# Adaptive-norm attention layers followed by a product-key routed expert layer

A Trainium2 kernel in raw Bass, and a series of changes to it. Each change is traced through the code, then its result is given.

After the attention layers, the kernel evaluates 128 blocks of 128 experts for 256 tokens. For each block SP loads `u` into a slot of `raw_all`, Activation copies out a high part, Pool subtracts to get a low part, PE multiplies into `zbank`, and Activation writes the gelu into `mat`, or into `zpast` for the tokens whose gates `mat` already holds. Blocks below `FIRST_Z` run while Vector does the top-16 routing in arena scratch; most of the rest alternate with 64 token groups whose one-hot gate products are multiplied into `mat`. The `v` blocks are then split in the same way, with Vector in place of Pool, and contracted with `mat` into four PSUM banks, followed by a gated residual and a final norm. Semaphores that start at 2 and count one per block, so that block b stands at b + 3, order the engines.

## The inputs

The reference program's inputs, by name, type and shape:

~~~text
x: float32 [1, 256, 1024]
c: float32 [1, 1024]
positions: int32 [1, 256]
norm_g: float32 [2, 1024]
ada_w: float32 [2, 1024, 3072]
ada_b: float32 [2, 3072]
nsa_w_in: float32 [1, 1024, 3632]
nsa_w_out: float32 [1, 1024, 1024]
nsa_q_norm: float32 [1, 64]
nsa_k_norm: float32 [1, 3, 64]
nsa_cmp_pe: float32 [1, 2, 32, 64]
nsa_cmp_w1: float32 [1, 2, 2048, 256]
nsa_cmp_b1: float32 [1, 2, 256]
nsa_cmp_w2: float32 [1, 2, 256, 64]
nsa_gate_b: float32 [1, 48]
moba_w_in: float32 [1, 1024, 2560]
moba_w_out: float32 [1, 1024, 1024]
moba_q_norm: float32 [1, 64]
moba_k_norm: float32 [1, 64]
c_2: float32 [1, 1024]
w_ada_2: float32 [1, 1024, 6144]
b_ada_2: float32 [1, 6144]
norm1_g_2: float32 [1, 1024]
w_in_2: float32 [1, 1024, 2304]
sink_a_2: float32 [1, 8]
t5_table_2: float32 [32, 8]
rpb_b_2: float32 [1, 8, 15, 31]
out_norm_a_2: float32 [1, 512]
out_norm_b_2: float32 [1, 512]
w_out_2: float32 [1, 1024, 1024]
norm2_g_2: float32 [1, 1024]
w_query_2: float32 [1, 1024, 2048]
sub_keys_2: float32 [1, 8, 2, 128, 128]
u_experts_2: float32 [1, 16384, 1024]
v_experts_2: float32 [1, 16384, 1024]
final_g_2: float32 [1024]
~~~

## The kernel

This version passes the check below. Parts that the changes do not touch are left out, as marked.

~~~python
from contextlib import ExitStack
import numpy as np
import concourse.bass as bass
from concourse import mybir
F32 = mybir.dt.float32
F32R = mybir.dt.float32r
I32 = mybir.dt.int32
U32 = mybir.dt.uint32
ALU = mybir.AluOpType
ACT = mybir.ActivationFunctionType
AX = mybir.AxisListType.X
P = 128
S = 256
NT = S // P
D = 1024
DC = D // P
HD = 64
NH = 16
NKV = 4
GQA = NH // NKV
ROT = HD // 4
HALF = ROT // 2
THETA = 500000.0
EPS = 1e-6
CMP_LEN, CMP_STRIDE = 32, 16
NCMP = (S - CMP_LEN) // CMP_STRIDE + 1
CPAD = 32
CMP_HID = 4 * HD
NPAIR = CMP_LEN * HD // P
NEG = -1e30
FLOOR = -1e29
WT = 512
RING = 3
ARENA = 32768
TOK = 4
FIRST_Z = 48
LEAD = 2
TAIL_Z = 4
HA, HB = 8, 8
KVA = 2
PH, PK, PTOP = 8, 128, 16
BLK = 4
COLS = [("c", 8), ("c_2", 8), ("norm_g", 16), ("ada_b", 48), ("b_ada_2", 48), ("norm1_g_2", 8), ("norm2_g_2", 8),
        ("out_norm_a_2", 4), ("out_norm_b_2", 4), ("nsa_cmp_b1", 4)]
ROWS = [("nsa_q_norm", HD), ("nsa_k_norm", 3 * HD), ("moba_q_norm", HD), ("moba_k_norm", HD), ("nsa_gate_b", 3 * NH),
        ("sink_a_2", HA)]
def offsets(table):
    at, out = 0, {}
    for name, n in table:
        out[name] = (at, at + n)
        at += n
    return out, at
COL_AT, NCOL = offsets(COLS)
ROW_AT, NROW = offsets(ROWS)
class Line:
    def __init__(self, nc, stack, eng, name):
        self.eng, self.sem, self.count, self.seen = eng, stack.enter_context(nc.semaphore(name)), 0, {}
        self.name = name
    def need(self, *marks):
        for m in marks:
            if m is not None and self.seen.get(m[0].name, 0) < m[1]:
                self.eng.wait_ge(m[0], m[1])
                self.seen[m[0].name] = m[1]
    def did(self, inst):
        self.count += 1
        inst.then_inc(self.sem, 1)
        return (self.sem, self.count)
    def last(self):
        return (self.sem, self.count) if self.count else None
class Load:
    def __init__(self, nc, stack, name):
        self.sem, self.n = stack.enter_context(nc.semaphore(name)), 0
    def did(self, inst):
        self.n += 16
        inst.then_inc(self.sem, 16)
        return (self.sem, self.n)
class Bank:
    def __init__(self, tensor):
        self.t, self.free = tensor, None
def program(nc, a, dbg):
    with ExitStack() as st:
        build(nc, st, a, dbg)
def build(nc, st, a, dbg):
    V, A, G, T, Y = (Line(nc, st, e, n) for e, n in (
        (nc.vector, "vec"), (nc.scalar, "act"), (nc.gpsimd, "pool"), (nc.tensor, "pe"), (nc.sync, "sp")))
    ve, ac, po, pe, sy = nc.vector, nc.scalar, nc.gpsimd, nc.tensor, nc.sync
    def sb(name, shape, dt=F32):
        return st.enter_context(nc.sbuf_tensor(name, shape, dt))
    arena = sb("arena", [P, ARENA])
    top = [0]
    def carve(shape, stack, dt=F32):
        n = int(np.prod(shape[1:]))
        at = top[0]
        top[0] = at + n
        assert top[0] <= ARENA, (top[0], ARENA)
        stack.callback(top.__setitem__, 0, at)
        view = arena[0:shape[0], at:at + n]
        if dt != F32:
            view = view.bitcast(dt)
        names = "abcd"[:len(shape) - 1]
        if len(shape) == 2:
            return view
        return view.rearrange(f"p ({' '.join(names)}) -> p {' '.join(names)}", **dict(zip(names, shape[1:])))
    stores = []
    def load(dst, src, name, eng=None):
        return Load(nc, st, name).did((eng or sy).dma_start(dst, src))
    def meet(with_loads=False):
        marks = [e.last() for e in (V, A, G, T)]
        for e in (V, A, G, T) if not with_loads else (V, A, G, T, Y):
            e.need(*[m for m in marks if m is not None])
    banks = [Bank(st.enter_context(nc.psum_tensor(f"bank{i}", [P, 512], F32))) for i in range(8)]
    turn = {"proj": 0, "spare": 0}
    spare_pair = [2]
    def proj_bank():
        b = banks[turn["proj"] % 2]
        turn["proj"] += 1
        return b
    def spare_bank():
        b = banks[spare_pair[0] + turn["spare"] % 2]
        turn["spare"] += 1
        return b
    later = []
    def run_later():
        due = later[:]
        later.clear()
        for work in due:
            work()
# ... lines 128 to 146 left out
    st.callback(layers.close)
    raw_all = sb("raw", [P, 4, D])
    ring = [raw_all[:].rearrange("p a n -> p (a n)")] + [carve([P, DC * WT], layers) for i in range(RING - 1)]
    hT = carve([P, DC, S], layers)
    def col(name, lo=0, hi=None):
        s, e = COL_AT[name]
        return cols[:, s + lo:(e if hi is None else s + hi)]
    def row(name, lo=0, hi=None):
        s, e = ROW_AT[name]
        return rows[:, s + lo:(e if hi is None else s + hi)]
# ... lines 157 to 163 left out
    def stream(src, chunks, width):
        i = streamed[0] % RING
        streamed[0] += 1
        Y.need(slot_free[i])
        tile = ring[i][:, 0:chunks * width].rearrange("p (c n) -> p c n", c=chunks)
        return tile, slot_load[i].did(sy.dma_start(tile, src.rearrange("(c p) n -> p c n", p=P))), i
    m_z = G.did(po.memset(ident[:], 0.0))
    G.need(m_z)
    m_ident = G.did(po.affine_select(out=ident[:], in_=ident[:], compare_op=ALU.not_equal, fill=1.0, base=0,
                                     pattern=[[-1, P]], channel_multiplier=1))
    m_z = G.did(po.memset(causal[:], 0.0))
    m_p = G.did(po.memset(pow_half[:], -0.5))
    m_ones = G.did(po.memset(ones[:], 1.0))
    m_c0 = G.did(po.memset(cmp_mask[:], 0.0))
    G.need(m_z)
    m_causal = G.did(po.affine_select(out=causal[:, P:S], in_=causal[:, P:S], compare_op=ALU.is_ge, fill=NEG, base=0,
                                      pattern=[[-1, P]], channel_multiplier=1))
    G.need(m_c0)
    for t in range(NT):
        m = G.did(po.affine_select(out=cmp_mask[:, t, :], in_=cmp_mask[:, t, :], compare_op=ALU.is_ge, fill=NEG,
                                   base=t * P - (CMP_LEN - 1), pattern=[[-CMP_STRIDE, CPAD]], channel_multiplier=1))
    G.need(m)
    m_cmask = G.did(po.memset(cmp_mask[:, :, NCMP:CPAD], NEG))
    m_iota = G.did(po.iota(iota_k[:], [[1, P]], base=0, channel_multiplier=0, allow_small_or_imprecise_dtypes=True))
    m_pow = m_p
    freq = carve([P, HALF], layers)
    ang = carve([P, 4, NT + 1, HALF], layers)
    posf = carve([P, NT + 1], layers)
    for j in range(HALF):
        m_f = G.did(po.memset(freq[:, j:j + 1], float(np.float32(THETA) ** np.float32(-2.0 * j / ROT))))
    V.need(m_pos)
    m = V.did(ve.tensor_copy(posf[:], pos_i[:]))
# ... lines 196 to 216 left out
    pi32 = 3.1415925
    m = V.did(ve.tensor_scalar(ang[:, 0], ang[:, 0], pi32, -pi32, ALU.min, ALU.max))
    V.need(m)
    m = V.did(ve.scalar_tensor_tensor(out=ang[:, 2], in0=ang[:, 0], scalar=-1.0, in1=ang[:, 0], op0=ALU.mult,
# ... lines 221 to 238 left out
    CHUNKS = 4
# ... lines 240 to 245 left out
    def ask_chunks():
        while chunk_count["asked"] < min(len(chunk_order), chunk_count["used"] + CHUNKS):
            i, (l, j, c) = chunk_count["asked"] % CHUNKS, chunk_order[chunk_count["asked"]]
            src = a["ada_w"][l] if l < 2 else a["w_ada_2"]
            A.need(chunk_free[i])
            chunk_mark[i] = chunk_load[i].did(ac.dma_start(chunk_buf[i], src[c * P:(c + 1) * P, j * WT:(j + 1) * WT]))
            chunk_count["asked"] += 1
    def ada_steps(layer, j):
# ... lines 254 to 294 left out
        def sum_partitions():
# ... lines 296 to 305 left out
            else:
# ... lines 307 to 310 left out
                A.need(acc_read[k], gate_read[gate_of(layer, j)])
                b.free = A.did(ac.activation(gate_row[gate_of(layer, j)][:, half * 512:(half + 1) * 512], b.t[:], ACT.Copy))
            ada_mark[layer, j] = b.free
        later.append(sum_partitions)
    def gate_of(layer, j):
        return 1 if layer == 1 or j >= 6 else 0
# ... lines 317 to 321 left out
    FIRST = fillers[0:4]
    chunk_order = [(*f, c) for f in fillers[4:] if not isinstance(f, str) for c in range(DC)]
    ada_mark = {}
    current = []
    def trickle(n):
        while n > 0:
            if not current:
                if not fillers or isinstance(fillers[0], str):
                    return
                current.append(ada_steps(*fillers.pop(0)))
                next(current[0])
            if next(current[0], "end") == "end":
                current.clear()
            n -= 1
    def ensure(layer, js):
        while any((layer, j) not in ada_mark for j in js):
            trickle(DC)
            run_later()
        return [ada_mark[layer, j] for j in js]
    def row_rstd(dst, src, width, marks, scratch):
        V.need(*marks)
        m = V.did(ve.tensor_tensor_reduce(out=scratch, in0=src, in1=src, scale=1.0, scalar=0.0, op0=ALU.mult,
                                          op1=ALU.add, accum_out=dst))
        V.need(m)
        m = V.did(ve.tensor_scalar(dst, dst, 1.0 / width, EPS, ALU.mult, ALU.add))
        G.need(m, m_pow)
        return G.did(po.tensor_tensor(dst, dst, pow_half[:, 0:1], ALU.pow))
    def to_columns(src, marks, put):
        out = []
# ... lines 351 to 380 left out
        def normalised(t):
            V.need(row_rstd(stat[:, t:t + 1], x[:, t, :], D, [x_mark[t]], xn[t]))
            m_xn[t] = V.did(ve.tensor_scalar(xn[t], x[:, t, :], stat[:, t:t + 1], None, ALU.mult))
        def turn_over(t):
            h_mark[t] = to_columns(xn[t], [m_xn[t]], scaled_columns(t, mod_a, ada[layer][:, shift:shift + DC]))
        def begin():
            V.need(A.last(), G.last())
            normalised(0)
            V.need(*ensure(layer, range(shift // 4, shift // 4 + 4)))
            m_mod = V.did(ve.scalar_tensor_tensor(out=mod_a[:], in0=ada[layer][:, scale:scale + DC], scalar=1.0,
                                                  in1=norm, op0=ALU.add, op1=ALU.mult))
            V.need(m_mod)
            A.need(m_mod)
        def finish():
            h_mark[:] = [None] * NT
            turn_over(0)
            normalised(1)
            later.append(lambda: turn_over(1))
# ... lines 399 to 425 left out
    def head_norm(src, dst, n, g, tab, post, tmp, marks, g_heads=None):
# ... lines 427 to 434 left out
        G.need(m, m_pow)
        m = G.did(po.tensor_tensor(hn[0:np_, 0:n], hn[0:np_, 0:n], pow_half[0:np_, 0:n], ALU.pow))
        V.need(m)
        m_src = V.did(ve.tensor_tensor(d3, s3, hn[0:np_, 0:n].unsqueeze(2).broadcast_to([np_, n, HD]), ALU.mult))
# ... lines 439 to 444 left out
        s_hi = sind[0:np_, tab, HALF:ROT].unsqueeze(1).broadcast_to([np_, n, HALF])
        G.did(po.tensor_tensor(t3[:, :, ROT:ROT + HALF], d3[:, :, HALF:ROT], s_lo, ALU.mult))
        G.did(po.tensor_tensor(t3[:, :, ROT + HALF:2 * ROT], d3[:, :, 0:HALF], s_hi, ALU.mult))
        m = G.did(po.tensor_tensor(t3[:, :, 0:ROT], d3[:, :, 0:ROT], cc, ALU.mult))
        G.need(m)
        return m_src, G.did(po.tensor_tensor(d3[:, :, 0:ROT], t3[:, :, 0:ROT], t3[:, :, ROT:2 * ROT], ALU.add))
    def q_tile_use(qT, j, tab_g, bufs):
        def use(t, ps, m):
            qn, tmp = bufs[t]
            m_src, mq = head_norm(ps, qn[:], 8, tab_g, t, HD ** -0.5, tmp[:], [m])
            def turn_over():
                b = spare_bank()
                T.need(b.free, mq, m_ident)
                for i in range(4):
                    last = pe.transpose(b.t[:, i * P:(i + 1) * P], qn[:, i * P:(i + 1) * P], ident[:])
                A.need(T.did(last))
                b.free = A.did(ac.activation(qT[:, 4 * j:4 * j + 4, t * P:(t + 1) * P],
                                             b.t[:].rearrange("p (i n) -> p i n", i=4), ACT.Copy))
            later.append(turn_over)
            return m_src
# ... lines 465 to 476 left out
            def turn_over():
                b = spare_bank()
                T.need(b.free, mk, m_ident)
                for i in range(NKV):
                    last = pe.transpose(b.t[:, i * P:(i + 1) * P], dup[:, i * P:(i + 1) * P], ident[:])
                A.need(T.did(last))
                b.free = A.did(ac.activation(kT[:, :, t * P:(t + 1) * P], b.t[:].rearrange("p (i n) -> p i n", i=NKV),
                                             ACT.Copy))
# ... lines 485 to 493 left out
    def add_outputs(head, n, v_dims, probs):
        c, half = head // 2, slice(HD * (head % 2), HD * (head % 2) + HD)
        key = (6 + c // 4, head % 2)
        out = banks[key[0]].t[half, (c % 4) * P:(c % 4 + n) * P].rearrange("p (h q) -> p h q", q=P)
        inst = pe.matmul(out, v_dims, probs, start=key not in opened, stop=True, skip_group_check=True)
        opened.add(key)
        return inst
    def attend(heads, branches, q_of, bias_of, first_of, causal_keys, marks, begin, done, sink=None):
# ... lines 502 to 515 left out
        def of_heads(x, hs):
            return x[:, hs[0]:hs[-1] + 1:2]
# ... lines 518 to 545 left out
        def normalise(u):
            t, w, hs, (_, _, _, gate) = units[u]
            sc, rs = prob_scale[:, u % 2, 0:len(hs)], of_heads(rsum[:, t, :], hs)
            V.need(m_ex[u])
            if sink is not None and hs[-1] < sink.shape[1]:
                V.need(V.did(ve.tensor_tensor(rs, rs, of_heads(esink[:, t, :], hs), ALU.add)))
            if gate is None:
                V.need(V.did(ve.tensor_scalar(sc, rs, 1e-30, None, ALU.max)))
                V.need(V.did(ve.reciprocal(sc, sc)))
            else:
# ... lines 556 to 561 left out
        def turned(u):
            t, w, hs, _ = units[u]
            b = banks[4 + u % 2]
            T.need(b.free, m_nm[u])
            for i in range(len(hs) * w // P):
                last = pe.transpose(b.t[:, i * P:(i + 1) * P], soft["probs"][u % 3][:, i * P:(i + 1) * P], ident[:])
            m_tr[u] = T.did(last)
            soft_read["probs"][u % 3] = m_tr[u]
            A.need(m_tr[u], soft_read["probsT"][u % 2])
            b.free = m_cp[u] = A.did(ac.activation(soft["probsT"][u % 2][:], b.t[:], ACT.Copy))
        def outputs(u):
            t, w, hs, (_, v_of, v_group, _) = units[u]
# ... lines 574 to 603 left out
    def times_z(zT):
        def done(t, m):
            V.need(m)
            out = []
            for half in range(2):
                cs, ts = slice(4 * half, 4 * half + 4), slice(t * P, (t + 1) * P)
                out.append(V.did(ve.tensor_tensor(hT[:, cs, ts], banks[6 + half].t[:].rearrange("p (c q) -> p c q", c=4),
                                                  zT[:, cs, ts], ALU.mult)))
            oz_mark[t] = out
            return out
        return done
# ... lines 615 to 645 left out
    def z_cols(zT, j):
        def use(i, ps, m):
            A.need(m)
            return A.did(ac.activation(zT[:, 4 * j + i, :], ps, ACT.Silu))
        return use
    def causal_bias(h, t, w):
        return causal[:, P:S] if w == P else causal[:]
    with ExitStack() as s0:
# ... lines 654 to 678 left out
        m_w2 = load(w2[:], a["nsa_cmp_w2"].rearrange("i (c p) d -> p i c d", p=P), "ld_w2", ac)
        mz1 = G.did(po.memset(hid[:], 0.0))
        mz2 = G.did(po.memset(vbd[:], 0.0))
        def x2_use(i2):
            def use(blk, ps, m):
                V.need(m)
                for g2 in range(2):
                    src = ps[g2 * HD:(g2 + 1) * HD, :].rearrange("p (m u) -> p u m", u=2)
                    for par in range(2):
                        mm = V.did(ve.tensor_copy(x2[par * HD:(par + 1) * HD, 2 * blk + g2, :], src[:, par, :]))
                return mm
            return use
# ... lines 691 to 702 left out
        def cmp_hidden(i):
# ... lines 704 to 712 left out
            for hb in range(2):
                m = A.did(ac.activation(hid[:, hb, :, 0:NCMP],
                                        b.t[:, hb * 64:hb * 64 + NKV * NCMP].rearrange("p (g n) -> p g n", g=NKV),
                                        ACT.Gelu_apprx_tanh, bias=col("nsa_cmp_b1", 2 * i + hb, 2 * i + hb + 1)))
            b.free = hid_mark[0] = m
        cmp_mark = {}
        def cmp_outputs(i):
# ... lines 720 to 725 left out
            if i == 0:
                _, mk = head_norm(b.t[:, 0:HD], kc_n[:, 0:HD], 1, row("nsa_k_norm", 0, HD), NT, 1.0, kc_t[:], [m])
                b.free = mk
                G.need(mk)
                mk = G.did(po.tensor_copy(kc_n[:, HD:2 * HD], kc_n[:, 0:HD]))
                def turn_over():
                    b2 = spare_bank()
                    T.need(b2.free, mk, m_ident)
                    V.need(T.did(pe.transpose(b2.t[:, 0:P], kc_n[:], ident[:])))
                    b2.free = cmp_mark["k"] = V.did(ve.tensor_copy(kcT[:], b2.t[:, 0:P]))
# ... lines 736 to 741 left out
        def keys_values(i):
            lo = NH * HD + (2 + 2 * i) * NKV * HD
            project(w_in[:, lo:lo + WT], WT,
                    kv_tile_use(kTs[i], vs[i], row("nsa_k_norm", (i + 1) * HD, (i + 2) * HD), bufs))
        def queries(j):
            project(w_in[:, j * WT:(j + 1) * WT], WT, q_tile_use(qT, j, row("nsa_q_norm"), qbufs))
        lo = NH * HD + 6 * NKV * HD
        def gate_use(t, ps, m):
            V.need(m, m_rows, A.last())
            m_s = V.did(ve.tensor_tensor(gtmp[:], ps, row("nsa_gate_b"), ALU.add))
            A.need(m_s)
            A.did(ac.activation(gates[:, :, t, :], gtmp[:].rearrange("p (h b) -> p b h", b=3), ACT.Sigmoid))
            return m_s
# ... lines 755 to 772 left out
        def cmp_scores(t):
# ... lines 774 to 789 left out
            V.need(m)
            m = V.did(ve.tensor_reduce(red[:, 0, :], sm3, AX, ALU.max))
            V.need(m)
            m = V.did(ve.tensor_scalar(red[:, 0, :], red[:, 0, :], FLOOR, None, ALU.max))
            V.need(m)
            m = V.did(ve.tensor_tensor(sm3, sm3, red[:, 0, :].unsqueeze(2).broadcast_to([P, NH, CPAD]), ALU.subtract))
            A.need(m)
            m = A.did(ac.activation(sm3, sm3, ACT.Exp))
            V.need(m)
            V.need(V.did(ve.tensor_reduce(red[:, 1, :], sm3, AX, ALU.add)))
            V.need(V.did(ve.tensor_scalar(red[:, 1, :], red[:, 1, :], 1e-30, None, ALU.max)))
            m = V.did(ve.reciprocal(red[:, 2, :], red[:, 1, :]))
            V.need(m)
# ... lines 803 to 808 left out
        def cmp_turned(t):
            T.need(cmp_probs[0], banks[4].free)
            for r in range(GQA):
                last = pe.transpose(banks[4].t[:, r * P:(r + 1) * P],
                                    smc[:, r % 2, NKV * (r // 2):NKV * (r // 2 + 1)].rearrange("p g n -> p (g n)"), ident[:])
            V.need(T.did(last))
            banks[4].free = cmp_copied[t] = V.did(ve.tensor_copy(cmp_pT[:, t], banks[4].t[:].rearrange("p (r q) -> p r q", r=GQA)))
        def cmp_values(t):
            T.need(cmp_copied[t], cmp_mark["v"])
            for par in range(2):
                for g in range(NKV):
                    add_outputs(GQA * g + par, 2, vbd[:, g, :], cmp_pT[:, t, par:GQA:2, :])
        stages = [(cmp_scores, 0), (cmp_turned, 0), (cmp_scores, 1), (cmp_turned, 1)]
        def run_stage(n):
            f, t = stages[n]
            f(t)
            if n + 1 < len(stages):
                later.append(lambda: run_stage(n + 1))
# ... lines 827 to 832 left out
        def branch(i):
            return (lambda h, w: kTs[i][half_of(h), h // GQA, 0:w],
                    lambda h, k: vs[i][:, k, (h // GQA) * HD:(h // GQA + 1) * HD], lambda h: h // GQA, gates[:, i + 1])
# ... lines 836 to 871 left out
    with ExitStack() as s2:
# ... lines 873 to 883 left out
        def q_use(first):
            def use(i, ps, m):
                A.need(m)
                return A.did(ac.activation(qT[:, first + i, :], ps, ACT.Copy, scale=HD ** -0.5))
            return use
        project_cols(w_in[:, 0:wa], wa, q_use(0))
        m_ba = load(bias_a[:], a["bias_a"], "ld_ba", ac)
        def ka_use(i, ps, m):
            V.need(m)
            for g in range(KVA):
                for dup in range(2):
                    mm = V.did(ve.tensor_copy(kaT[dup * HD:(dup + 1) * HD, g, :], ps[g * HD:(g + 1) * HD, :]))
            return mm
        kv_w, *kv_rest = stream(w_in[:, wa:wa + 2 * wk], DC, 2 * wk)
        project_cols(None, wk, ka_use, (kv_w[:, :, 0:wk], *kv_rest))
        def v_use(dst):
            def use(t, ps, m):
                V.need(m)
                return V.did(ve.tensor_copy(dst[:, t, :], ps))
            return use
# ... lines 904 to 907 left out
        def kb_use(i, ps, m):
            V.need(m)
            return V.did(ve.tensor_copy(kbT[:, i, :], ps))
# ... lines 911 to 916 left out
        def bias_of(h, t, w):
            return bias_a[:, h, P * (1 - t):P * (3 - t)] if h < HA else bias_b[:, t, h - HA, :]
# ... lines 919 to 921 left out
        def normed(t, m):
# ... lines 923 to 933 left out
            def sum_squares():
# ... lines 935 to 943 left out
                G.need(b.free, m_pow)
                V.need(G.did(po.tensor_tensor(rstds[:, t, :], rstds[:, t, :], pow_half[:, 0:2], ALU.pow)))
            later.append(sum_squares)
            return oz_mark[t]
# ... lines 948 to 956 left out
        gated_out(a["w_out_2"], 2, s2, begin, lambda t, half: rstds[:, t, half:half + 1])
        assert not fillers
        if "x3" in dbg:
            Y.need(*x_mark)
            stores.append(load(dbg["x3"].rearrange("(t p) d -> p t d", p=P), x[:], "st_x3"))
        finish()
        run_later()
        meet()
    split = {}
    for name in ("u", "v"):
        split[name] = [[sb(f"{name}_{part}{k}", [P, D], F32R) for k in range(2)] for part in ("hi", "lo")]
    h_hi, h_lo = sb("h_hi", [P, DC, S], F32R), sb("h_lo", [P, DC, S], F32R)
    a_hi, a_lo = ([sb(f"a_{part}{k}", [P, S], F32R) for k in range(2)] for part in ("hi", "lo"))
    zpast = [gate_row[0][:, k * S:(k + 1) * S] for k in range(2)]
    def new_sem(name):
        return st.enter_context(nc.semaphore(name))
    s_uhi, s_ulo, s_vhi, s_vlo, s_z, s_gelu, s_a, s_out, s_link = (
        new_sem(n) for n in ("s_uhi", "s_ulo", "s_vhi", "s_vlo", "s_z", "s_gelu", "s_a", "s_out", "s_link"))
    for e, s in ((ac, s_uhi), (po, s_ulo), (ac, s_vhi), (ve, s_vlo), (pe, s_z), (ac, s_gelu), (ve, s_a), (pe, s_out), (ve, s_link)):
        e.sem_inc(s, 2)
    mat = arena[:, 0:PK * S].rearrange("p (e t) -> p e t", e=PK)
    zbank, outb = banks[0:2], banks[4:8]
    quad = [(split[n][0][k][:], split[n][1][k][:]) for n in ("u", "v") for k in range(2)]
    s_quad = [new_sem(f"s_load_quad{k}") for k in range(4)]
    def z_product(b, slot, k):
        pe.wait_ge(s_ulo, b + 3)
        pe.wait_ge(s_gelu, b + 1)
        u_hi, u_lo = (quad[slot][x].rearrange("p (c e) -> p c e", c=DC) for x in range(2))
        n = 0
        for c in range(DC):
            for u, h in ((u_hi, h_hi), (u_hi, h_lo), (u_lo, h_hi)):
                last = pe.matmul(zbank[k].t[:, 0:S], u[:, c, :], h[:, c, :], start=n == 0, stop=n == 3 * DC - 1)
                n += 1
        last.then_inc(s_z, 1)
    def out_matmuls(b, k, slot):
        pe.wait_ge(s_vlo, b + 3)
        pe.wait_ge(s_a, b + 3)
        for t in range(NT):
            for n, (x, y) in enumerate(((a_hi, 0), (a_hi, 1), (a_lo, 0))):
                for h in range(2):
                    last = pe.matmul(outb[2 * t + h].t[:], x[k][:, t * P:(t + 1) * P],
                                     quad[slot][y][:, h * 512:(h + 1) * 512], start=b == 0 and n == 0,
                                     stop=b == PK - 1 and n == 2, skip_group_check=True)
        last.then_inc(s_out, 1)
    def split_a(b, k, src):
        ve.wait_ge(s_out, b + 1)
        ve.tensor_copy(a_hi[k][:], src).then_inc(s_link, 1)
        ve.wait_ge(s_link, b + 3)
        ve.tensor_tensor(a_lo[k][:], src, a_hi[k][:].bitcast(F32), ALU.subtract).then_inc(s_a, 1)
    def quad_load(b, slot):
        if not isinstance(b, int):
            sy.wait_ge(s_ulo, b - 1)
        sy.dma_start(raw_all[:, slot, :], a["u"][bass.ds(b, 1)].rearrange("o p n -> (o p) n")).then_inc(s_quad[slot], 16)
    def quad_split(b, turn, slot):
        ac.wait_ge(s_quad[slot], turn * 16 + 16)
        if not isinstance(b, int):
            ac.wait_ge(s_z, b - 1)
        ac.activation(quad[slot][0], raw_all[:, slot, :], ACT.Copy).then_inc(s_uhi, 1)
        po.wait_ge(s_uhi, b + 3)
        po.tensor_tensor(quad[slot][1], raw_all[:, slot, :], quad[slot][0].bitcast(F32), ALU.subtract).then_inc(s_ulo, 1)
    with ExitStack() as s3:
        V.need(*[m for ms in h_mark for m in ms])
        m_hh = V.did(ve.tensor_copy(h_hi[:], hT[:]))
        V.need(m_hh)
        m_hl = V.did(ve.tensor_tensor(h_lo[:], hT[:], h_hi[:].bitcast(F32), ALU.subtract))
        top[0] = max(top[0], FIRST_Z * S)
        qsT = carve([P, 2 * PH, S], s3)
        keysT = carve([P, 2 * PH, PK], s3)
        sc = carve([P, NT, 2 * PH, PK], s3)
        sc2 = carve([P, 2, PK], s3)
        top_v, top_f = (carve([P, NT, PH, 2, PTOP], s3) for _ in range(2))
        top_i = carve([P, NT, PH, 2, PTOP], s3, U32)
        cand, eq = (qsT[:, 8 * x:8 * x + 8, :].rearrange("p (h) (i j) -> p h i j", j=PTOP) for x in range(2))
        cand2 = carve([P, 2, PTOP * PTOP], s3)
        best = carve([P, PH, PTOP], s3)
        best_i = carve([P, PH, PTOP], s3, U32)
        rank_u = carve([P, 2, PH, PTOP], s3, U32)
        rank = carve([P, 2, PH, PTOP], s3)
        hk = carve([P, NT, 3, PH, PTOP], s3)
        weight = carve([P, NT, PH, PTOP], s3)
        gsum = carve([P, PH], s3)
        m_keys = load(keysT, a["keysT"], "ld_keys", ac)
        def top16(src, work, vals, idx, marks):
            V.need(V.last(), *marks)
            m = V.did(ve.max(vals[:, 0:8], src))
            V.need(m)
            V.did(ve.max_index(idx[:, 0:8], vals[:, 0:8], src))
            m = V.did(ve.match_replace(work, vals[:, 0:8], src, -3.4e38))
            V.need(m)
            m = V.did(ve.max(vals[:, 8:16], work))
            V.need(m)
            return V.did(ve.max_index(idx[:, 8:16], vals[:, 8:16], work))
        m_scored = []
        def scores(j, m_q):
            for t in range(NT):
                b = banks[2 + t]
                T.need(b.free, m_q, m_keys)
                for i in range(4):
                    hh = 4 * j + i
                    last = pe.matmul(b.t[:, i * PK:(i + 1) * PK], qsT[:, hh, t * P:(t + 1) * P], keysT[:, hh, :],
                                     start=True, stop=True)
                m = T.did(last)
                m_scored[:] = [m]
                A.need(m)
                b.free = m_sc = A.did(ac.activation(sc[:, t, 4 * j:4 * j + 4, :], b.t[:].rearrange("p (i n) -> p i n", i=4),
                                                    ACT.Copy))
                for hh in range(4 * j, 4 * j + 4):
                    top16(sc[:, t, hh, :], sc2[:, hh % 2, :], top_v[:, t, hh // 2, hh % 2, :], top_i[:, t, hh // 2, hh % 2, :],
                          [m_sc])
        for j in range(4):
            def use(i, ps, m, j=j):
                A.need(m)
                return A.did(ac.activation(qsT[:, 4 * j + i, :], ps, ACT.Copy))
            project_cols(a["w_query_2"][:, j * WT:(j + 1) * WT], WT, use)
            later.append(lambda j=j, m_q=A.last(): scores(j, m_q))
        Y.need(slot_free[0])
        for k in range(4):
            quad_load(k, k)
        run_later()
        for k in range(4):
            quad_split(k, 0, k)
        for e in (T, Y, A, G):
            e.need(m_hl, T.last(), A.last())
        def kept_block(i, k, ahead):
            b = i * 4 + k
            z_product(b, k, k % 2)
            ac.wait_ge(s_z, b + 3)
            ac.activation(mat[:, bass.ds(b, 1), :].rearrange("p o t -> p (o t)"), zbank[k % 2].t[:, 0:S],
                          ACT.Gelu_apprx_tanh).then_inc(s_gelu, 1)
            if ahead:
                if isinstance(b, int):
                    sy.wait_ge(s_ulo, b + 3)
                    ac.wait_ge(s_z, b + 3)
                quad_load(b + 4, k)
                quad_split(b + 4, i + 1, k)
        with nc.Fori(0, FIRST_Z // 4 - 1, engines=(mybir.EngineType.SP, mybir.EngineType.Activation, mybir.EngineType.Pool,
                                                   mybir.EngineType.PE)) as i:
            for k in range(4):
                kept_block(i, k, True)
        for k in range(4):
            kept_block(FIRST_Z // 4 - 1, k, k < 3)
        for t in range(NT):
            V.need(V.last())
# ... lines 1100 to 1107 left out
            m = V.did(ve.tensor_scalar(rank_u[:, 1], best_i, 15, None, ALU.bitwise_and))
            V.need(m)
            m = V.did(ve.tensor_copy(rank, rank_u))
            for side in range(2):
                V.need(m, m_iota)
                m = V.did(ve.tensor_tensor(eq, rank[:, side].unsqueeze(3).broadcast_to([P, PH, PTOP, PTOP]),
                                           iota_k[:, 0:PTOP].unsqueeze(1).unsqueeze(1).broadcast_to([P, PH, PTOP, PTOP]),
                                           ALU.is_equal))
                V.need(m)
                m = V.did(ve.tensor_tensor(eq, eq, top_f[:, t, :, side, :].unsqueeze(2).broadcast_to([P, PH, PTOP, PTOP]),
                                           ALU.mult))
                V.need(m)
                m = V.did(ve.tensor_reduce(hk[:, t, side], eq, AX, ALU.add))
            V.need(m)
            m = V.did(ve.tensor_tensor(weight[:, t], best, best[:, :, 0:1].broadcast_to([P, PH, PTOP]), ALU.subtract))
        A.need(m)
        m = A.did(ac.activation(weight, weight, ACT.Exp))
        for t in range(NT):
            V.need(m, V.last())
            mm = V.did(ve.tensor_reduce(gsum, weight[:, t], AX, ALU.add))
            V.need(mm)
            mm = V.did(ve.reciprocal(gsum, gsum))
            V.need(mm)
            mm = V.did(ve.tensor_tensor(hk[:, t, 2], weight[:, t], gsum.unsqueeze(2).broadcast_to([P, PH, PTOP]), ALU.mult))
            b = banks[2 + t]
            T.need(mm, b.free)
            for i in range(3):
                last = pe.transpose(b.t[:, i * P:(i + 1) * P], hk[:, t, i].rearrange("p h k -> p (h k)"), ident[:])
            mm = T.did(last)
            V.need(mm)
            b.free = V.did(ve.tensor_copy(hkT[:, :, t * P:(t + 1) * P], b.t[:, 0:3 * P].rearrange("p (i n) -> p i n", i=3)))
        if "hk" in dbg:
            Y.need(V.last())
            stores.append(load(dbg["hk"], hkT[:], "st_hk"))
            V.need(stores[-1])
        m_hkT = V.last()
    layers.close()
    n_group = S // TOK
    s_one, s_weighted, s_gm, s_gc, s_gx, s_past = (
        new_sem(n) for n in ("s_one", "s_weighted", "s_gate_mm", "s_gate_copy", "s_gate_mul", "s_past"))
    one_hot = split["v"][0][1][:].rearrange("p (k j n) -> p k j n", k=2, j=TOK)
    weighted = raw_all[:, 3, :].rearrange("p (k j n) -> p k j n", k=2, j=TOK)
    iota_w = iota_k[:].unsqueeze(1).broadcast_to([P, TOK, P])
    z_before = [FIRST_Z + LEAD + (g + 1) * (PK - FIRST_Z - LEAD - TAIL_Z) // n_group for g in range(n_group)]
    def u_slot(b):
        return (b - FIRST_Z) % 3
    def u_next(b):
        if b >= PK:
            return
        slot = u_slot(b)
        sy.wait_ge(s_ulo, b)
        quad_load(b, slot)
        turn = FIRST_Z // 4 + (b - FIRST_Z) // 3
        ac.wait_ge(s_z, b)
        quad_split(b, turn, slot)
    def gate_bank(g):
        return banks[2 + g % 6]
    def one_hots(g):
        k = g % 2
        if g == 0:
            ve.wait_ge(s_ulo, FIRST_Z + 2)
            ve.wait_ge(s_z, FIRST_Z + 2)
        if g >= 2:
            ve.wait_ge(s_gm, g - 1)
        ve.tensor_tensor(one_hot[:, k], iota_w, hkT[:, 0, g * TOK:(g + 1) * TOK].unsqueeze(2).broadcast_to([P, TOK, P]),
                         ALU.is_equal).then_inc(s_one, 1)
        for j in range(TOK):
            t = g * TOK + j
            last = ve.tensor_scalar(weighted[:, k, j, :], iota_k[:], hkT[:, 1, t:t + 1], hkT[:, 2, t:t + 1], ALU.is_equal,
                                    ALU.mult)
        last.then_inc(s_weighted, 1)
    def gate_matmuls(g):
        pe.wait_ge(s_one, g + 1)
        pe.wait_ge(s_weighted, g + 1)
        if g >= 6:
            pe.wait_ge(s_gc, g - 5)
            pe.wait_ge(s_gx, g - 5)
        for j in range(TOK):
            last = pe.matmul(gate_bank(g).t[:, j * P:(j + 1) * P], one_hot[:, g % 2, j, :].bitcast(F32),
                             weighted[:, g % 2, j, :], start=True, stop=True)
        last.then_inc(s_gm, 1)
    def gates_of(g, lo, hi):
        return gate_bank(g).t[:].rearrange("p (k e) -> p e k", k=TOK)[:, lo:hi, :], mat[:, lo:hi, g * TOK:(g + 1) * TOK]
    def gate_copy(g):
        src, dst = gates_of(g, z_before[g], PK)
        ac.wait_ge(s_gm, g + 1)
        ac.activation(dst, src, ACT.Copy).then_inc(s_gc, 1)
    def gate_multiply(g):
        src, dst = gates_of(g, 0, z_before[g])
        ve.wait_ge(s_gelu, z_before[g] + 2)
        ve.wait_ge(s_gc, g + 1)
        ve.tensor_tensor(dst, src, dst, ALU.mult).then_inc(s_gx, 1)
    past_count, zpast_used = [0], [0, 0]
    def gelus(b, done):
        k = b % 2
        ac.wait_ge(s_z, b + 3)
        if done:
            ac.wait_ge(s_past, zpast_used[k])
            last = ac.activation(zpast[k][:, 0:done], zbank[k].t[:, 0:done], ACT.Gelu_apprx_tanh)
        if done < S:
            last = ac.activation(mat[:, b, done:S], zbank[k].t[:, done:S], ACT.Gelu_apprx_tanh)
        last.then_inc(s_gelu, 1)
    def past_multiply(b, done):
        k = b % 2
        if done:
            ve.wait_ge(s_gelu, b + 3)
            ve.tensor_tensor(mat[:, b, 0:done], mat[:, b, 0:done], zpast[k][:, 0:done], ALU.mult).then_inc(s_past, 1)
            past_count[0] += 1
            zpast_used[k] = past_count[0]
    ac.wait_ge(*m_hkT)
    po.wait_ge(*m_hkT)
    for b in range(FIRST_Z, FIRST_Z + LEAD):
        z_product(b, u_slot(b), b % 2)
        gelus(b, 0)
        u_next(b + 3)
    one_hots(0)
    one_hots(1)
    for g in range(n_group):
        done = g * TOK
        for b in range(z_before[g - 1] if g else FIRST_Z + LEAD, z_before[g]):
            z_product(b, u_slot(b), b % 2)
            gelus(b, done)
            u_next(b + 3)
            past_multiply(b, done)
        gate_matmuls(g)
        gate_copy(g)
        gate_multiply(g)
        if g + 2 < n_group:
            one_hots(g + 2)
    s_vquad = [new_sem(f"s_load_vquad{k}") for k in range(4)]
    V_ORDER = (3, 1, 2, 0)
    def last_u(slot):
        return max(b for b in range(FIRST_Z, PK) if u_slot(b) == slot)
    def v_load(b):
        slot = V_ORDER[b % 4]
        if b >= 4:
            sy.wait_ge(s_vlo, b - 1)
        elif slot == 3:
            sy.wait_ge(s_gm, n_group)
        else:
            sy.wait_ge(s_ulo, last_u(slot) + 3)
        sy.dma_start(raw_all[:, slot, :], a["v"][b]).then_inc(s_vquad[slot], 16)
    def v_hi(b):
        slot = V_ORDER[b % 4]
        ac.wait_ge(s_vquad[slot], 16 * (b // 4) + 16)
        if b >= 4:
            ac.wait_ge(s_out, b - 1)
        elif slot == 3:
            ac.wait_ge(s_gm, n_group)
        else:
            ac.wait_ge(s_z, last_u(slot) + 3)
        ac.activation(quad[slot][0], raw_all[:, slot, :], ACT.Copy).then_inc(s_vhi, 1)
    def v_lo(b):
        slot = V_ORDER[b % 4]
        ve.wait_ge(s_vhi, b + 3)
        ve.tensor_tensor(quad[slot][1], raw_all[:, slot, :], quad[slot][0].bitcast(F32), ALU.subtract).then_inc(s_vlo, 1)
    v_load(0)
    for b in range(PK - TAIL_Z, PK):
        z_product(b, u_slot(b), b % 2)
        gelus(b, S)
        u_next(b + 3)
        past_multiply(b, S)
    for b in range(1, 3):
        v_load(b)
    for b in range(3):
        v_hi(b)
        v_lo(b)
    for e in (ve, pe):
        e.wait_ge(s_gx, n_group)
        e.wait_ge(s_gc, n_group)
    ve.wait_ge(s_past, past_count[0])
    split_a(0, 0, mat[:, 0, :])
    for b in range(PK):
        if b + 3 < PK:
            v_load(b + 3)
            v_hi(b + 3)
            v_lo(b + 3)
        if b + 1 < PK:
            split_a(b + 1, (b + 1) % 2, mat[:, b + 1, :])
        out_matmuls(b, b % 2, V_ORDER[b % 4])
    for e in (ve, ac, pe):
        e.wait_ge(s_out, PK + 2)
    tmp = arena[:, 0:D]
    final_slot = V_ORDER[(PK - 4) % 4]
    sy.wait_ge(s_vlo, PK - 4 + 3)
    final_g = raw_all[:, final_slot, :]
    m_fg = load(final_g, a["final_g"].broadcast_to([P, D]), "ld_final_g")
    V.need(*[m for m in (A.last(),) if m])
    for t in range(NT):
        V.need(V.last())
        for h in range(2):
            m = V.did(ve.tensor_tensor(tmp[:, h * 512:(h + 1) * 512], outb[2 * t + h].t[:],
                                       gate_row[1][:, h * 512:(h + 1) * 512], ALU.mult))
        V.need(m)
        m = V.did(ve.tensor_tensor(x[:, t, :], x[:, t, :], tmp, ALU.add))
        m = row_rstd(stat[:, t:t + 1], x[:, t, :], D, [m], tmp)
        V.need(m, m_fg)
        m = V.did(ve.scalar_tensor_tensor(out=x[:, t, :], in0=x[:, t, :], scalar=stat[:, t:t + 1],
                                          in1=final_g, op0=ALU.mult, op1=ALU.mult))
        Y.need(m)
        stores.append(load(a["out"].rearrange("(t p) d -> t p d", p=P)[t], x[:, t, :], f"st_out{t}"))
    for m in stores:
        sy.wait_ge(*m)
def t5_buckets(rel):
    half, exact = 16, 8
    n = np.abs(rel)
    nf = np.maximum(n, 1).astype(np.float32)
    large = exact + (np.log(nf / np.float32(exact)) / np.float32(np.log(128 / exact)) * np.float32(half - exact)).astype(np.int32)
    return np.where(rel > 0, half, 0) + np.where(n < exact, n, np.minimum(large, half - 1))
DEBUG = {}
def kernel(**inputs):
# ... lines 1319 to 1328 left out
    arrays["pos"] = _np.stack([pos[:P], pos[P:], _np.tile(cpos, NKV)], axis=1)
# ... lines 1330 to 1347 left out
    arrays["bias_b"] = bb.reshape(HB, NT, P, S).transpose(2, 1, 0, 3)
    arrays["keysT"] = f["sub_keys_2"][0].reshape(2 * PH, PK, P).transpose(2, 0, 1)
    arrays["u"] = f["u_experts_2"][0].reshape(PK, PK, DC, P).transpose(1, 3, 2, 0).reshape(PK, P, D)
    arrays["v"] = f["v_experts_2"][0].reshape(PK, PK, D).transpose(1, 0, 2)
    arrays["final_g"] = f["final_g_2"][None, :]
    arrays["ada_b"] = f["ada_b"]
    arrays["b_ada_2"] = f["b_ada_2"]
    arrays = {k: _np.ascontiguousarray(v) for k, v in arrays.items()}
    nc = _bacc.Bacc("TRN2", target_bir_lowering=False, num_devices=1, dynamic_dma_scratch_size=1024)
    aps = {k: nc.dram_tensor(f"in_{k}", v.shape, _mybir.dt.from_np(v.dtype), kind="ExternalInput").ap()
           for k, v in arrays.items()}
    aps["out"] = nc.dram_tensor("out", (S, D), F32, kind="ExternalOutput").ap()
    dbg = {k: nc.dram_tensor(f"dbg_{k}", s, F32, kind="ExternalOutput").ap() for k, s in DEBUG.items()}
# ... lines 1361 to 1364 left out
~~~

## The check

Each version is built for the chip and then run in the instruction-level simulator with its race detector on. The run must end, and the outputs must be finite and agree with the reference within bounds. A version can fail by a data race (a PSUM bank conflict among them), a semaphore race, a deadlock, NaN or inf, wrong values, a read of memory that it has not written, or a refusal by the build. The simulator fills memory that was never written with NaN and refuses most reads of bytes that still belong to an earlier tile.

## Change 1, to the kernel above

~~~diff
--- before.py
+++ after.py
@@ -33,8 +33,8 @@
 RING = 3
 ARENA = 32768
 TOK = 4
-FIRST_Z = 48
-LEAD = 2
+FIRST_Z = 40
+LEAD = 4
 TAIL_Z = 4
 HA, HB = 8, 8
 KVA = 2
~~~

The change sets `FIRST_Z` to 40 and `LEAD` to 4, so fewer blocks run in the first loop and more follow it. Two things are to be checked: whether the scratch carved above `max(top[0], FIRST_Z * S)` stays clear of the `mat` rows written by `kept_block`, and whether `turn` in `u_next` equals the loads made on each `s_quad` semaphore.

`nc.Fori` makes 40 // 4 - 1 = 9 trips of four blocks and four more follow, so `kept_block` writes `mat` rows 0 to 39. A row is 256 columns, so these fill arena columns 0 to 10239. `max(top[0], FIRST_Z * S)` is at least 10240, and every carve for the routing lies at or above it. Rows from 40 up are written by `gelus` and `gate_copy` after `ac.wait_ge(*m_hkT)`, by `gate_multiply` after `s_gc`, and by `past_multiply` after `s_gelu`. `m_hkT` is Vector's last routing operation, so the scratch is finished by then.

Each of the four `s_quad` semaphores gets one load before the loop and nine in it, which is 10. The last kept blocks with `k < 3` load blocks 40, 41 and 42 into slots 0, 1 and 2 as the 11th, and `i + 1` is 10, so `quad_split` awaits 176. `u_next(43)` goes to slot 0 with `turn` 10 + 1 = 11 and awaits 192, the 12th load there. Each three blocks add one load per slot and one to `turn`.

`one_hots(0)` awaits 42, which is block 39, the last user of slot 3.

Verdict: it passes the check.

Result: the version passed the check.

## Change 2, on top of change 1

This one passes the check and is taken as given; some later changes start from it.

~~~diff
--- before.py
+++ after.py
@@ -978,8 +978,15 @@
     zbank, outb = banks[0:2], banks[4:8]
     quad = [(split[n][0][k][:], split[n][1][k][:]) for n in ("u", "v") for k in range(2)]
     s_quad = [new_sem(f"s_load_quad{k}") for k in range(4)]
+    LAG = FIRST_Z + LEAD + 3
+    s_ulo_late = new_sem("s_ulo_late")
+    def u_lo_ready(engine, b):
+        if isinstance(b, int) and b >= LAG:
+            engine.wait_ge(s_ulo_late, b - LAG + 1)
+        else:
+            engine.wait_ge(s_ulo, b + 3)
     def z_product(b, slot, k):
-        pe.wait_ge(s_ulo, b + 3)
+        u_lo_ready(pe, b)
         pe.wait_ge(s_gelu, b + 1)
         u_hi, u_lo = (quad[slot][x].rearrange("p (c e) -> p c e", c=DC) for x in range(2))
         n = 0
@@ -1014,12 +1021,35 @@
         ac.activation(quad[slot][0], raw_all[:, slot, :], ACT.Copy).then_inc(s_uhi, 1)
         po.wait_ge(s_uhi, b + 3)
         po.tensor_tensor(quad[slot][1], raw_all[:, slot, :], quad[slot][0].bitcast(F32), ALU.subtract).then_inc(s_ulo, 1)
+    def u_slot(b):
+        return (b - FIRST_Z) % 3
+    def u_fetch(b):
+        slot = u_slot(b)
+        u_lo_ready(sy, b - 3)
+        quad_load(b, slot)
+        ac.wait_ge(s_quad[slot], (FIRST_Z // 4 + (b - FIRST_Z) // 3) * 16 + 16)
+        ac.wait_ge(s_z, b)
+        ac.activation(quad[slot][0], raw_all[:, slot, :], ACT.Copy).then_inc(s_uhi, 1)
+    def pool_u_lo(b):
+        slot = u_slot(b)
+        po.wait_ge(s_uhi, b + 3)
+        po.tensor_tensor(quad[slot][1], raw_all[:, slot, :], quad[slot][0].bitcast(F32), ALU.subtract).then_inc(s_ulo, 1)
+    def vector_u_lo(b):
+        slot = u_slot(b)
+        ve.wait_ge(s_uhi, b + 3)
+        ve.tensor_tensor(quad[slot][1], raw_all[:, slot, :], quad[slot][0].bitcast(F32), ALU.subtract).then_inc(s_ulo_late, 1)
+    def lead_block(b):
+        z_product(b, u_slot(b), b % 2)
+        ac.wait_ge(s_z, b + 3)
+        ac.activation(mat[:, b, :], zbank[b % 2].t[:, 0:S], ACT.Gelu_apprx_tanh).then_inc(s_gelu, 1)
+        u_fetch(b + 3)
+        pool_u_lo(b + 3)
     with ExitStack() as s3:
         V.need(*[m for ms in h_mark for m in ms])
         m_hh = V.did(ve.tensor_copy(h_hi[:], hT[:]))
         V.need(m_hh)
         m_hl = V.did(ve.tensor_tensor(h_lo[:], hT[:], h_hi[:].bitcast(F32), ALU.subtract))
-        top[0] = max(top[0], FIRST_Z * S)
+        top[0] = max(top[0], (FIRST_Z + LEAD) * S)
         qsT = carve([P, 2 * PH, S], s3)
         keysT = carve([P, 2 * PH, PK], s3)
         sc = carve([P, NT, 2 * PH, PK], s3)
@@ -1129,6 +1159,8 @@
             mm = V.did(ve.reciprocal(gsum, gsum))
             V.need(mm)
             mm = V.did(ve.tensor_tensor(hk[:, t, 2], weight[:, t], gsum.unsqueeze(2).broadcast_to([P, PH, PTOP]), ALU.mult))
+            for k in range(2):
+                lead_block(FIRST_Z + 2 * t + k)
             b = banks[2 + t]
             T.need(mm, b.free)
             for i in range(3):
@@ -1149,17 +1181,6 @@
     weighted = raw_all[:, 3, :].rearrange("p (k j n) -> p k j n", k=2, j=TOK)
     iota_w = iota_k[:].unsqueeze(1).broadcast_to([P, TOK, P])
     z_before = [FIRST_Z + LEAD + (g + 1) * (PK - FIRST_Z - LEAD - TAIL_Z) // n_group for g in range(n_group)]
-    def u_slot(b):
-        return (b - FIRST_Z) % 3
-    def u_next(b):
-        if b >= PK:
-            return
-        slot = u_slot(b)
-        sy.wait_ge(s_ulo, b)
-        quad_load(b, slot)
-        turn = FIRST_Z // 4 + (b - FIRST_Z) // 3
-        ac.wait_ge(s_z, b)
-        quad_split(b, turn, slot)
     def gate_bank(g):
         return banks[2 + g % 6]
     def one_hots(g):
@@ -1215,11 +1236,6 @@
             past_count[0] += 1
             zpast_used[k] = past_count[0]
     ac.wait_ge(*m_hkT)
-    po.wait_ge(*m_hkT)
-    for b in range(FIRST_Z, FIRST_Z + LEAD):
-        z_product(b, u_slot(b), b % 2)
-        gelus(b, 0)
-        u_next(b + 3)
     one_hots(0)
     one_hots(1)
     for g in range(n_group):
@@ -1227,7 +1243,9 @@
         for b in range(z_before[g - 1] if g else FIRST_Z + LEAD, z_before[g]):
             z_product(b, u_slot(b), b % 2)
             gelus(b, done)
-            u_next(b + 3)
+            u_fetch(b + 3)
+            if b + 2 >= LAG:
+                vector_u_lo(b + 2)
             past_multiply(b, done)
         gate_matmuls(g)
         gate_copy(g)
@@ -1238,6 +1256,7 @@
     V_ORDER = (3, 1, 2, 0)
     def last_u(slot):
         return max(b for b in range(FIRST_Z, PK) if u_slot(b) == slot)
+    assert [last_u(k) for k in V_ORDER[1:]] == [PK - 3, PK - 2, PK - 1]
     def v_load(b):
         slot = V_ORDER[b % 4]
         if b >= 4:
@@ -1245,7 +1264,7 @@
         elif slot == 3:
             sy.wait_ge(s_gm, n_group)
         else:
-            sy.wait_ge(s_ulo, last_u(slot) + 3)
+            u_lo_ready(sy, last_u(slot))
         sy.dma_start(raw_all[:, slot, :], a["v"][b]).then_inc(s_vquad[slot], 16)
     def v_hi(b):
         slot = V_ORDER[b % 4]
@@ -1261,29 +1280,42 @@
         slot = V_ORDER[b % 4]
         ve.wait_ge(s_vhi, b + 3)
         ve.tensor_tensor(quad[slot][1], raw_all[:, slot, :], quad[slot][0].bitcast(F32), ALU.subtract).then_inc(s_vlo, 1)
-    v_load(0)
-    for b in range(PK - TAIL_Z, PK):
-        z_product(b, u_slot(b), b % 2)
-        gelus(b, S)
-        u_next(b + 3)
-        past_multiply(b, S)
-    for b in range(1, 3):
+    z_product(PK - 4, u_slot(PK - 4), 0)
+    gelus(PK - 4, S)
+    u_fetch(PK - 1)
+    vector_u_lo(PK - 2)
+    past_multiply(PK - 4, S)
+    for b in range(3):
         v_load(b)
-    for b in range(3):
-        v_hi(b)
-        v_lo(b)
+    z_product(PK - 3, u_slot(PK - 3), 1)
+    gelus(PK - 3, S)
+    v_hi(0)
+    vector_u_lo(PK - 1)
     for e in (ve, pe):
         e.wait_ge(s_gx, n_group)
         e.wait_ge(s_gc, n_group)
+    split_a(0, 0, mat[:, 0, :])
+    past_multiply(PK - 3, S)
+    z_product(PK - 2, u_slot(PK - 2), 0)
+    gelus(PK - 2, S)
+    v_hi(1)
+    v_lo(0)
+    past_multiply(PK - 2, S)
+    z_product(PK - 1, u_slot(PK - 1), 1)
+    gelus(PK - 1, S)
+    v_hi(2)
+    v_lo(1)
+    past_multiply(PK - 1, S)
+    v_lo(2)
     ve.wait_ge(s_past, past_count[0])
-    split_a(0, 0, mat[:, 0, :])
     for b in range(PK):
         if b + 3 < PK:
             v_load(b + 3)
             v_hi(b + 3)
-            v_lo(b + 3)
         if b + 1 < PK:
             split_a(b + 1, (b + 1) % 2, mat[:, b + 1, :])
+        if b + 3 < PK:
+            v_lo(b + 3)
         out_matmuls(b, b % 2, V_ORDER[b % 4])
     for e in (ve, ac, pe):
         e.wait_ge(s_out, PK + 2)
~~~

## Change 3, on top of change 2

~~~diff
--- before.py
+++ after.py
@@ -1181,6 +1181,17 @@
     weighted = raw_all[:, 3, :].rearrange("p (k j n) -> p k j n", k=2, j=TOK)
     iota_w = iota_k[:].unsqueeze(1).broadcast_to([P, TOK, P])
     z_before = [FIRST_Z + LEAD + (g + 1) * (PK - FIRST_Z - LEAD - TAIL_Z) // n_group for g in range(n_group)]
+    def u_slot(b):
+        return (b - FIRST_Z) % 3
+    def u_next(b):
+        if b >= PK:
+            return
+        slot = u_slot(b)
+        sy.wait_ge(s_ulo, b)
+        quad_load(b, slot)
+        turn = FIRST_Z // 4 + (b - FIRST_Z) // 3
+        ac.wait_ge(s_z, b)
+        quad_split(b, turn, slot)
     def gate_bank(g):
         return banks[2 + g % 6]
     def one_hots(g):
@@ -1236,6 +1247,11 @@
             past_count[0] += 1
             zpast_used[k] = past_count[0]
     ac.wait_ge(*m_hkT)
+    po.wait_ge(*m_hkT)
+    for b in range(FIRST_Z, FIRST_Z + LEAD):
+        z_product(b, u_slot(b), b % 2)
+        gelus(b, 0)
+        u_next(b + 3)
     one_hots(0)
     one_hots(1)
     for g in range(n_group):
~~~

The change restores `u_next`, a second `u_slot`, Pool's wait on `m_hkT`, and the loop over the `LEAD` blocks after `layers.close()`, with the `lead_block` calls kept. Two things are to be checked: whether the `quad` slots hold blocks `FIRST_Z` to `FIRST_Z + LEAD - 1` when that loop reads them, and whether `s_z`, `s_gelu` and `s_uhi` still count one increment per block.

The kept `lead_block` calls run first, and their `u_fetch(b + 3)` puts blocks 43 and 46 in slot 0, 44 in slot 1 and 45 in slot 2. The restored loop then calls `z_product` for blocks 40 to 43 on slots 0, 1, 2 and 0, so none of its first three blocks is in its slot any more.

SP's queue breaks first. For block 46 it awaited 46 on `s_ulo`, then issued the 13th load on `s_quad[0]`, which will end at 208. Its next line is `u_next(43)`, whose wait for 43 is already met, so `quad_load` writes `raw_all[:, 0, :]` at once. The count 46 shows only that load 12, ending at 192, has landed. The Trainium skill's page "DMA: Bandwidth & Descriptors" says that two DMAs on one queue may finish their writes in either order, so the two loads race.

The counts also fail: `s_z` and `s_gelu` stand at 46 after the lead blocks and four repeats add four, while `s_uhi` goes from 49 to 53. PE meets this later, behind `z_product(43)` and the `hk` transposes.

Verdict: it fails with a data race.

Result: the version failed with a data race.

~~~text
RaceCondition: Single-core race (core 0)
WRITE(raw) without proper synchronization with prior op WRITE(raw) that updates s_load_quad0 to 208, but this WRITE only waited on s_load_quad0 >= 192. Both are SDMA packets (numbered per (queue, engine) ring, over the whole run, in the order their producers registered them): prior is packets on HWDGE queue of SP (qSPDynamicHW) engines 0,1,2,3,4,5,6,7,8,9,10,11,12,13,14,15 (#82 on engine 0); current is packets on HWDGE queue of SP (qSPDynamicHW) engines 0,1,2,3,4,5,6,7,8,9,10,11,12,13,14,15 (#83 on engine 0): same ring (engine 0), but no packet from #82 up to (not including) #83 carries DMB or [cut]
[cut]
~~~

## Change 4, on top of change 2

~~~diff
--- before.py
+++ after.py
@@ -1264,7 +1264,7 @@
         elif slot == 3:
             sy.wait_ge(s_gm, n_group)
         else:
-            u_lo_ready(sy, last_u(slot))
+            sy.wait_ge(s_ulo, last_u(slot) + 3)
         sy.dma_start(raw_all[:, slot, :], a["v"][b]).then_inc(s_vquad[slot], 16)
     def v_hi(b):
         slot = V_ORDER[b % 4]
~~~

The change makes the first `v_load` into slots 1, 2 and 0 wait on `s_ulo` for `last_u(slot) + 3`, in place of calling `u_lo_ready`. Two things are to be checked: whether the increments made on `s_ulo` reach `last_u(slot) + 3`, and whether the wait orders the last `u` read of `raw_all` in that slot before the DMA that overwrites it.

`V_ORDER[1]` is slot 1, and the last block that `u_slot` puts there is 125, so `v_load(1)` asks `s_ulo` for 128. Slots 2 and 0 end with blocks 126 and 127, for 129 and 130. `s_ulo` starts at 2; Pool adds for blocks 0 to 42 in `quad_split` and 43 to 46 in `pool_u_lo`, and stops at 49. Blocks 47 to 127 are split by `vector_u_lo`, which adds to `s_ulo_late`. Nothing takes `s_ulo` to 128.

The last `u` reads of slot 1 are Activation's copy and Vector's subtraction of block 125. The second follows the first through `s_uhi` and reports on `s_ulo_late`, so the awaited semaphore has no link to it. The overwriting DMA never starts.

SP stays at `v_load(1)`. `v_hi(0)` used slot 3 and left `s_vhi` at 3. Activation waits in `v_hi(1)` for 16 on `s_vquad[1]`, and Vector waits in `v_lo(1)` for 4 on `s_vhi`. PE finishes `out_matmuls(0)` and waits for 4 on `s_vlo`. Pool waits for Vector in the final norm. No engine can add to `s_ulo`, so all of them stop.

Verdict: it deadlocks.

Result: the version deadlocked.

~~~text
DeadlockException: Deadlock detected!
simulate(): machine quiescent with 9 timeline(s) still parked — deadlock:
  The program has branches, so an instruction said to be still to come may never run.
  Core 0: SP is stuck at I-10046 (DMACopy, kernel.py:1268): s_ulo (Sem123) is 49 and must be >= 128. Everything found on this core that adds to it has run; PL I-5679 (TensorTensor, kernel.py:1036) is the last in program order.
  Core 0: DVE is stuck at I-10162 (TensorTensor, kernel.py:1282): s_vhi (Sem124) is 3 and must be >= 4. ACT I-10124 (Activation, kernel.py:1278) would add 1, but comes 1 instruction after I-10123, where ACT is stuck; 126 more instructions would add to it.
[cut]
~~~

## Change 5, on top of change 2

~~~diff
--- before.py
+++ after.py
@@ -1159,8 +1159,6 @@
             mm = V.did(ve.reciprocal(gsum, gsum))
             V.need(mm)
             mm = V.did(ve.tensor_tensor(hk[:, t, 2], weight[:, t], gsum.unsqueeze(2).broadcast_to([P, PH, PTOP]), ALU.mult))
-            for k in range(2):
-                lead_block(FIRST_Z + 2 * t + k)
             b = banks[2 + t]
             T.need(mm, b.free)
             for i in range(3):
@@ -1256,7 +1254,6 @@
     V_ORDER = (3, 1, 2, 0)
     def last_u(slot):
         return max(b for b in range(FIRST_Z, PK) if u_slot(b) == slot)
-    assert [last_u(k) for k in V_ORDER[1:]] == [PK - 3, PK - 2, PK - 1]
     def v_load(b):
         slot = V_ORDER[b % 4]
         if b >= 4:
@@ -1264,7 +1261,7 @@
         elif slot == 3:
             sy.wait_ge(s_gm, n_group)
         else:
-            u_lo_ready(sy, last_u(slot))
+            sy.wait_ge(s_ulo, last_u(slot) + 3)
         sy.dma_start(raw_all[:, slot, :], a["v"][b]).then_inc(s_vquad[slot], 16)
     def v_hi(b):
         slot = V_ORDER[b % 4]
~~~

The change removes the `lead_block` calls and the assertion on `last_u`, and has `v_load` wait on `s_ulo` for `last_u(slot) + 3`. Two things are to be checked: whether other code still computes `mat` blocks `FIRST_Z` to `FIRST_Z + LEAD - 1` and makes the increments that `z_product` awaits, and whether `s_ulo` reaches the count that `v_load` awaits.

In the version it starts from, `lead_block` is the only caller of `z_product` for blocks 40 to 43, and of `u_fetch` and `pool_u_lo` for blocks 43 to 46. The kept blocks end at 39, having loaded and split up to block 42, and the main loop begins at `FIRST_Z + LEAD`, 44. With the calls gone, `mat` rows 40 to 43 get no gelu, `s_z` and `s_gelu` stand at 42, and Pool leaves `s_ulo` at 45.

PE enters `z_product(44, ...)`, where `u_lo_ready` asks `s_ulo` for 47. SP enters `u_fetch(47)`, which asks for the same 47 through `u_lo_ready(sy, b - 3)`. Pool has no further block to split, so neither passes. Activation waits in `gelus(44, 0)` for 47 on `s_z`. Vector passes `one_hots(0)` and `one_hots(1)`, then waits in `gate_multiply(0)` for `z_before[0] + 2`, 47, on `s_gelu`. Pool waits for Vector in the final norm, and the kernel deadlocks.

The second place fails too: `v_load(1)` would ask `s_ulo` for 128. SP does not get that far, because `u_fetch(47)` precedes it on the queue.

Verdict: it deadlocks.

Result: the version deadlocked.

~~~text
DeadlockException: Deadlock detected!
simulate(): machine quiescent with 7 timeline(s) still parked — deadlock:
  The program has branches, so an instruction said to be still to come may never run.
  Core 0: SP is stuck at I-5588 (DMACopy, kernel.py:1016): s_ulo (Sem123) is 45 and must be >= 47. Everything found on this core that adds to it has run; PL I-5299 (TensorTensor, kernel.py:1023) is the last in program order.
  Core 0: PE is stuck at I-5560 (EventSemaphore, just before kernel.py:995): s_ulo (Sem123) is 45 and must be >= 47. Everything found on this core that adds to it has run; PL I-5299 (TensorTensor, kernel.py:1023) is the last in program order.
[cut]
~~~

## Change 6, to the kernel above

~~~diff
--- before.py
+++ after.py
@@ -1288,9 +1288,8 @@
     for e in (ve, ac, pe):
         e.wait_ge(s_out, PK + 2)
     tmp = arena[:, 0:D]
-    final_slot = V_ORDER[(PK - 4) % 4]
-    sy.wait_ge(s_vlo, PK - 4 + 3)
-    final_g = raw_all[:, final_slot, :]
+    sy.wait_ge(s_ulo, PK + 2)
+    final_g = raw_all[:, 0, :]
     m_fg = load(final_g, a["final_g"].broadcast_to([P, D]), "ld_final_g")
     V.need(*[m for m in (A.last(),) if m])
     for t in range(NT):
~~~

The change loads `final_g` into slot 0 of `raw_all` after a wait on `s_ulo` for `PK + 2`, in place of `final_slot` after a wait on `s_vlo`. Two things are to be checked: whether `v_hi` and `v_lo` have finished every read of slot 0 before that DMA starts, and whether `s_ulo` reaches `PK + 2` by that point.

`V_ORDER[3]` is slot 0, so `v` blocks 3, 7, up to 127 use `raw_all[:, 0, :]`, 32 loads on `s_vquad[0]`. `v_load(127)` awaits `s_vlo` 126, which is block 123, the 31st load, ending at 496. It then issues the 32nd, ending at 512. Activation's `v_hi(127)` awaits 512 and Vector's `v_lo(127)` follows it. The next DMA on SP is `final_g` into the same slot. The loop that awaits `s_out` covers `ve`, `ac` and `pe`, not SP.

Pool's `s_ulo` starts at 2 and gains one for each of 128 blocks, so it does reach `PK + 2`, 130. It reaches it with the last `u` block, and SP already awaited 130 in `v_load(1)`, because `last_u(1)` is 127. The wait therefore says nothing about `v` block 127.

SP issues the `final_g` load right behind the load of block 127. The Trainium skill's page "DMA: Bandwidth & Descriptors" says that one queue does not order the writes of two DMAs. Both write slot 0, and the reads of `v_hi(127)` and `v_lo(127)` are unprotected as well. This is a data race.

Verdict: it fails with a data race.

Result: the version failed with a data race.

~~~text
RaceCondition: Single-core race (core 0)
WRITE(raw) without proper synchronization with prior op WRITE(raw) that updates s_load_vquad0 to 512, but this WRITE only waited on s_load_vquad0 >= 496. Both are SDMA packets (numbered per (queue, engine) ring, over the whole run, in the order their producers registered them): prior is packets on HWDGE queue of SP (qSPDynamicHW) engines 0,1,2,3,4,5,6,7,8,9,10,11,12,13,14,15 (#291 on engine 0); current is packets on HWDGE queue of SP (qSPDynamicHW) engines 0,1,2,3,4,5,6,7,8,9,10,11,12,13,14,15 (#292 on engine 0): same ring (engine 0), but no packet from #291 up to (not including) #292 carries  [cut]
[cut]
~~~
